# A change to a kernel

A Trainium2 kernel in Tile. Each change is traced through the code before it is run; then its result is given, and at the end why.

## The inputs

From the reference program:

~~~python
D_MODEL = 1024
BATCH = 1
SEQ = 256
DEPTH = 1
N_HEADS_A = 8
HEAD_DIM = 64
N_KV_GROUPS = 2
Q_PER_GROUP = N_HEADS_A // N_KV_GROUPS
D_ATTN = N_HEADS_A * HEAD_DIM
D_KV = N_KV_GROUPS * HEAD_DIM
CMP_BLOCK = 32
CMP_STRIDE = 16
CMP_HIDDEN = 256
SLC_BLOCK = 64
N_SELECT = 16
N_LOCAL = 2
WINDOW = 512
Q_CHUNK = 128
ATTN_SCALE = HEAD_DIM ** -0.5
NEG = -1e30
FORCE_SCORE = 1e4
D_RNN = D_MODEL
N_RNN_BLOCKS = 16
RNN_BLOCK = D_RNN // N_RNN_BLOCKS
CONV_WIDTH = 4
LRU_C = 8.0
D_FF = 4 * D_MODEL
EPS = 1e-6
IN_SIZES = (D_ATTN, D_KV, D_KV, D_KV, D_KV, D_KV, D_KV, N_HEADS_A * 3, D_RNN, D_RNN, D_MODEL, D_MODEL)
IN_SPLITS = tuple(int(v) for v in np.cumsum(IN_SIZES)[:-1])
D_IN = int(sum(IN_SIZES))
NA_HEADS = 8
NB_HEADS = 8
NB_KV_HEADS = 2
GRID_W = 64
NA_KH_MAX = 8
NA_KW = 16
WIN = 128
BLOCK = 128
ROPE_THETA = 10000.0
D_FF_2 = 2816
WIDTH_A = NA_HEADS * HEAD_DIM
WIDTH_BQ = NB_HEADS * HEAD_DIM
WIDTH_BKV = NB_KV_HEADS * HEAD_DIM
_drawn_inputs = setup_inputs
def setup_inputs(seed=0):
    out = dict(first_inputs(seed))
    for name, value in second_inputs(seed + 1).items():
        if name != "x":
            out[name + "_2"] = value
    return out
def setup_inputs(seed=0):
    import zlib
    import numpy as np
    out = dict(_drawn_inputs(seed))
    spreads = {}
    factors = {'norm1_w': 6.506,
     'cmp_pos_k': 8.0,
     'cmp_pos_v': 3.28,
     'conv_b': 3.733,
     'lru_b_a': 8.0,
     'lru_b_i': 8.0,
     'norm2_w': 2.992,
     'ffn1_norm_2': 6.591,
     'mix_norm_2': 8.0,
     'na_rpb_2': 6.469,
     'sink_logit_2': 8.0,
     'ffn2_norm_2': 7.382,
     'final_norm_2': 2.737}
    for name, (base, spread) in spreads.items():
        noise = np.random.default_rng([zlib.crc32(name.encode()), seed]).standard_normal(out[name].shape)
        drawn = base * np.exp(spread * noise) if base else spread * noise
        out[name] = __import__('jax').numpy.asarray(drawn.astype(out[name].dtype))
    for name, factor in factors.items():
        out[name] = (out[name] * factor).astype(out[name].dtype)
    return out
~~~

## The kernel

This version passes the check below. Parts that the changes do not touch are left out, as marked.

~~~python
import numpy as np
import concourse.bacc as bacc
import concourse.bass as bass
import concourse.tile as tile
from concourse import mybir
from concourse.bass_utils import run_bass_kernel_spmd
F32 = mybir.dt.float32
F32R = mybir.dt.float32r
AF = mybir.ActivationFunctionType
ALU = mybir.AluOpType
AX = mybir.AxisListType
P = 128
T = 256
# ... lines 14 to 21 left out
class Plan:
# ... lines 23 to 26 left out
    def add(self, key, name, rows, cols):
# ... lines 28 to 56 left out
def _constants():
# ... lines 58 to 60 left out
    causal = np.zeros((P, 384))
# ... lines 62 to 71 left out
    band = np.abs(q[:, :, None] - np.arange(T)[None, None, :]) <= 128
# ... lines 73 to 100 left out
def _vectors(a):
    parts = [_cols(a["norm1_w"][0])]
# ... lines 103 to 106 left out
    first = np.ascontiguousarray(np.concatenate(parts, 1))
    parts = []
# ... lines 109 to 129 left out
class Prog:
    def __init__(self, nc, tc, ctx_pools, d, dbg=None):
        self.nc, self.tc, self.d, self.dbg = nc, tc, d, dbg
        self.pools = ctx_pools
# ... lines 134 to 137 left out
        for key, name, rows, cols in blocks:
            self.plan.add(key, name, rows, cols)
        self.steps.append((fn, [b[0] for b in blocks]))
# ... lines 141 to 194 left out
    def table(self, group, **kw):
        ins = self.nc.scalar.activation(**kw)
        if not self.groups or self.groups[-1][0] != group:
            self.groups.append((group, []))
        if len(self.groups) > 1:
            for before in self.groups[-2][1]:
                self.behind(ins, before)
        self.groups[-1][1].append(ins)
        return ins
    def ps(self, tag, name):
        return self.pools[tag].tile([P, 512], F32, tag=tag, name=name)
    def big(self, name, dt=F32, shape=(P, 8, T)):
        return self.pools["big"].tile(list(shape), dt, tag="big", name=name)
    def tmp(self, name, dt=F32, n=512, tag="tmp"):
        return self.pools["tmp"].tile([P, n], dt, tag=tag, name=name)
    def small(self, shape, name, dt=F32):
        return self.pools["sm"].tile(list(shape), dt, tag="sm" + str(int(np.prod(shape[1:]))), name=name)
    def mm3(self, out, wh, wl, xh, xl, start, stop, wside=True):
# ... lines 213 to 217 left out
        for r, (a, b) in enumerate(seq):
            mm(out, a, b, start=start and r == 0, stop=stop and r == 2, skip_group_check=True)
    def split2(self, hi, lo, src, scale=1.0):
        nc = self.nc
        if isinstance(scale, float) and scale == 1.0:
            nc.scalar.activation(out=hi, in_=src, func=AF.Copy)
            nc.vector.tensor_tensor(out=lo, in0=src, in1=hi.bitcast(F32), op=ALU.subtract)
        else:
            nc.scalar.activation(out=hi, in_=src, func=AF.Copy, scale=scale)
            nc.vector.scalar_tensor_tensor(out=lo, in0=src, scalar=scale, in1=hi.bitcast(F32), op0=ALU.mult, op1=ALU.subtract)
    def fm(self, tag, name, nk, npair, x, evac, rows=None, cols=None, lead=2, hold=2, after=None, pool="g"):
# ... lines 229 to 231 left out
        def part(p, k0, k1):
            blocks = [((tag, k, n), name, rows(k), cols(n)) for k in range(k0, k1) for n in (2 * p, 2 * p + 1)]
            def fn():
                if k0 == 0:
                    st[p] = self.ps(pool, f"{tag}_{p}")
                b = st[p]
                for k in range(k0, k1):
# ... lines 239 to 242 left out
                if k1 == nk:
# ... lines 244 to 262 left out
def build(nc, tc, d, out, es, dbg=None):
    pools = {}
    def pool(name, bufs, space=None):
        kw = {"space": space} if space is not None else {}
        pools[name] = es.enter_context(tc.tile_pool(name=name, bufs=bufs, **kw))
    pool("raw", 3)
    pool("whi", 5)
    pool("wlo", 5)
# ... lines 271 to 276 stand in the diff
    PS = bass.MemoryType.PSUM
    pool("g", 3, PS)
    pool("s", 2, PS)
    pool("t", 2, PS)
    pool("o", 1, PS)
    G = Prog(nc, tc, pools, d, dbg)
    one = pools["one"]
    V = {}
    S = {}
    def keep(name, shape, dt=F32):
        t = one.tile(list(shape), dt, tag=name, name=name)
        S[name] = t
        return t
# ... lines 290 to 292 left out
    def constants(key, names):
        n = sum(CONST[k].shape[1] for k in names)
        t = one.tile([P, n], F32, tag="cst", name=key)
        o = 0
        for k in names:
            w = CONST[k].shape[1]
            S[k] = t[:, o:o + w]
            o += w
        return nc.sync.dma_start(out=t, in_=d[key])
    def both(name, shape, n=None):
# ... lines 303 to 309 stand in the diff
            nc.tensor.matmul(hb, hot[:, :P], hot, start=True, stop=True)
        warm = G.small((P, 1), "warm")
        nc.vector.memset(warm, 1.0)
        nc.scalar.activation(out=warm, in_=warm, func=AF.Sigmoid)
        ones = keep("ones", (P, 2))
        nc.vector.memset(ones, 1.0)
        nc.vector.memset(keep("mhalf", (P, 2)), -0.5)
        res = G.big("res")
        S["res"] = res
        vec = keep("vec", (P, NVEC))
# ... lines 320 to 326 left out
        vec2 = keep("vec2", (P, NVEC2))
# ... lines 328 to 334 left out
        S["u0h"], S["u0l"] = G.big("u0h", F32R), G.big("u0l", F32R)
        for k in range(8):
            G.split2(S["u0h"][:, k, :], S["u0l"][:, k, :], res[:, k, :], V["norm1"][:, k:k + 1])
    def rstd_of(ss, name, n=2, add=EPS):
        v = G.small((P, n), "v_" + name)
        nc.vector.tensor_scalar(out=v, in0=ss, scalar1=1.0 / D, scalar2=add, op0=ALU.mult, op1=ALU.add)
        r = G.small((P, n), "rs_" + name)
        nc.gpsimd.tensor_tensor(out=r, in0=v, in1=S["mhalf"][:, :n], op=ALU.pow)
# ... lines 343 to 349 stand in the diff
        if scale is None:
            nc.scalar.activation(out=dst, in_=src, func=AF.Square)
        else:
            for k in range(2):
                nc.scalar.activation(out=dst[:, k * T:(k + 1) * T], in_=src[:, k * T:(k + 1) * T], func=AF.Square,
                                     scale=scale[:, k:k + 1])
        if p:
            nc.vector.tensor_tensor(out=S[key], in0=S[key], in1=dst, op=ALU.add)
    def sumsq_cols(keys):
        b = G.ps("t", "ssq_" + keys[0])
        v = b[:, :len(keys) * 4].rearrange("p (a i c) -> p a i c", a=len(keys), i=2)
        for a, key in enumerate(keys):
            nc.vector.tensor_tensor(out=S[key][:, :T], in0=S[key][:, :T], in1=S[key][:, T:], op=ALU.add)
            for i in range(2):
                nc.tensor.matmul(v[:, a, i, :], S[key][:, i * P:(i + 1) * P], S["ones"], start=True, stop=True)
        return v
    def bcast(col, name):
        b = G.ps("t", "bc_" + name)
        for i in range(2):
            nc.tensor.transpose(b[:, i * P:(i + 1) * P], col[:, i:i + 1].to_broadcast([P, P]), S["ident"])
        r = one.tile([P, T], F32, tag="rb_" + name[:1], name="rb_" + name)
        nc.scalar.activation(out=r, in_=b[:, :T], func=AF.Copy)
# ... lines 372 to 374 left out
    def pair(t, p):
        return t[:, 2 * p:2 * p + 2, :]
    def v2(b):
        return b.rearrange("p (k t) -> p k t", k=2)
    def norm_in(key, wkey, acc):
        def nxt(p):
            if p == 0:
                S[key + "h"] = G.big(key + "h", F32R)
                S[key + "l"] = G.big(key + "l", F32R)
            for k in (2 * p, 2 * p + 1):
                G.split2(S[key + "h"][:, k, :], S[key + "l"][:, k, :], S["res"][:, k, :], V[wkey][:, k:k + 1])
            sumsq_acc(acc, p, pair(S["res"], p).rearrange("p k t -> p (k t)"))
# ... lines 387 to 390 left out
    def norm_chain(v, name):
        ss = G.small((P, 2), "ssc" + name)
# ... lines 393 to 395 left out
        S["rb" + name] = bcast(r, name)
    G.step(setup)
    xu = lambda k: (S["u0h"][:, k, :], S["u0l"][:, k, :])
    def norm0():
        G.split_to(5)
        G.load_to(4)
# ... lines 402 to 408 stand in the diff
            if p:
                nc.vector.tensor_tensor(out=S["acc1"], in0=S["acc1"], in1=sq, op=ALU.add)
        norm_fin("acc1", "A")
    def ev_kcvc(p, b):
        S["kcvc"] = b
    def kcvc_fin():
        b = S["kcvc"]
        kv = G.tmp("kv_sb")
        nc.vector.tensor_tensor(out=v2(kv), in0=v2(b), in1=two(S["rbA"]), op=ALU.mult)
        S["cmpA"] = G.big("cmpA", shape=(P, 4, 512))
        src = S["cmpA"][:, 0:2, :].rearrange("p g (k t) -> p g k t", k=2)
        S["cmp_src"] = src
        kv3 = kv.rearrange("p (k t) -> p k t", k=2)
# ... lines 422 to 441 stand in the diff
        G.behind(nc.sync.dma_start(out=S["vec2"], in_=d["vec2"]), G.raw_ins[6])
# ... lines 443 to 448 stand in the diff
        gts = keep("gates", (P, 2, 24))
        hc = G.small((P, 2), "halfcol")
        nc.vector.tensor_scalar(out=hc, in0=S["colA"], scalar1=0.5, scalar2=None, op0=ALU.mult)
        banks = [G.ps("g", f"vg{i}") for i in range(2)]
        for k in range(8):
            wh, wl = G.wt(("vg", k))
            for i in range(2):
                sl = slice(i * P, (i + 1) * P)
                G.mm3(banks[i][:, :280], wh, wl, S["u0h"][:, k, sl], S["u0l"][:, k, sl], k == 0, k == 7, wside=False)
        for i in range(2):
            for br in range(2):
                h, l = (S[key][:, i, br].rearrange("p (u c) -> p u c", u=3)[:, 0:3:2, :] for key in ("vh", "vl"))
                src = banks[i][:, br * P:(br + 1) * P].rearrange("p (g c) -> p g c", g=2)
# ... lines 462 to 467 stand in the diff
        G.plan.close()
    def cmp_x():
        t = G.big("cmpB", F32R, (P, 2, 16, 64))
        S["cxs"] = t
        for kv in range(2):
            h, l = (t[:, kv, :, 32 * a:32 * a + 32].rearrange("p j (g n) -> p g j n", g=2) for a in range(2))
            src = S["cmp_src"][:, :, kv, :].rearrange("p g (n j e) -> p g j n e", n=16, j=8)[:, :, :, :, 0]
            for a in range(2):
                sl = slice(8 * a, 8 * a + 8)
                for g in range(2):
                    G.split2(h[:, g, sl, 0:15], l[:, g, sl, 0:15], src[:, g, :, a:a + 15])
            pos = V["pos"][:, kv, None, :, None].to_broadcast([P, 2, 16, 1])
            G.split2(h[:, :, :, 15:16], l[:, :, :, 15:16], pos)
    def cmp_w1(q):
        kv, j0 = q // 4, 4 * (q % 4)
        def fn():
            if q == 0:
                S["cmph"] = G.ps("t", "cmph")
            b = S["cmph"][:, kv * T:(kv + 1) * T]
            for j in range(j0, j0 + 4):
                w = G.wt(("cw1", kv, j))
                for r in range(2):
                    nc.tensor.matmul(b[:64, :], S["cxs"][:, kv, j, :], w[r], start=j == 0 and r == 0, stop=j == 15 and r == 1,
                                     skip_group_check=True)
            if q == 7:
                hs = G.tmp("cmp_hs")
# ... lines 494 to 496 left out
    def cmp_hT():
        b = G.ps("t", "cmphT")
# ... lines 499 to 503 left out
        hid = keep("cmp_hid", (P, 2, 2, 32))
        b3 = b[:, 0:128].rearrange("p (a c) -> p a c", a=4)
        nc.vector.tensor_copy(hid.rearrange("p a b c -> p (a b) c"), b3)
        pos = S["cmp_hid"].rearrange("p a b c -> p (a b) c")[:, :, 15:16]
        h3 = hid.rearrange("p a b (g n) -> p (a b) g n", g=2)
        for g in range(2):
            nc.vector.tensor_tensor(out=h3[:, :, g, 0:15], in0=h3[:, :, g, 0:15], in1=pos.to_broadcast([P, 4, 15]), op=ALU.add)
    def cmp_fin():
        hid = S["cmp_hid"]
        u = G.tmp("cmp_u")[:, 0:128].rearrange("p (a b c) -> p a b c", a=2, b=2)
        nc.vector.scalar_tensor_tensor(out=u, in0=hid, scalar=0.044715, in1=hid, op0=ALU.mult, op1=ALU.mult)
        nc.vector.scalar_tensor_tensor(out=u, in0=u, scalar=1.0, in1=hid, op0=ALU.add, op1=ALU.mult)
        nc.scalar.activation(out=u, in_=u, func=AF.Tanh, scale=float(np.sqrt(2.0 / np.pi)))
        nc.vector.scalar_tensor_tensor(out=hid, in0=u, scalar=1.0, in1=hid, op0=ALU.add, op1=ALU.mult)
    def cmp_w2():
        hid = S["cmp_hid"]
        rep = G.tmp("cmp_rep")[:, :256].rearrange("p (h r c) -> p h r c", h=2, r=4)
        nc.vector.tensor_copy(rep, hid[:, 1, :, None, :].to_broadcast([P, 2, 4, 32]))
        b = G.ps("t", "cmpo")
        for ht in range(2):
            nc.tensor.matmul(b[:, 0:32], V["w2k"][:, ht, :], hid[:, 0, ht, :], start=ht == 0, stop=ht == 1)
# ... lines 525 to 533 stand in the diff
        t = one.tile([P, 1536], F32R, tag="side", name="vc_parts")
        S["vch"], S["vcl"] = t[:, 0:512], t[:, 512:1024]
        G.split2(S["vch"], S["vcl"], vc, 0.5)
    def gate_cols(j=None):
        g5 = S["gates"].rearrange("p i (s j b) -> p i s j b", s=2, j=4)
        return g5
    def cmp_attn():
# ... lines 541 to 552 stand in the diff
        nc.vector.tensor_tensor(out=t3, in0=t3, in1=mx[:, :, None].to_broadcast([P, 16, 16]), op=ALU.subtract)
        G.table("exp", out=t, in_=t, func=AF.Exp)
        nc.vector.tensor_tensor(out=t, in0=t, in1=S["cmp_ok"], op=ALU.mult)
        sm = G.small((P, 16), "cmpsum")
        nc.vector.tensor_reduce(out=sm, in_=t3, axis=AX.X, op=ALU.add)
        nc.vector.tensor_scalar(out=sm, in0=sm, scalar1=1e-20, scalar2=None, op0=ALU.max)
        rc = G.small((P, 16), "cmprc")
        nc.vector.reciprocal(rc, sm)
        f = G.small((P, 16), "cmpf")
        for i in range(2):
            nc.vector.tensor_tensor(out=f[:, 8 * i:8 * i + 8].rearrange("p (j s) -> p j s", j=4),
                                    in0=rc[:, 8 * i:8 * i + 8].rearrange("p (j s) -> p j s", j=4),
                                    in1=S["gates"][:, i, :].rearrange("p (s j b) -> p j s b", s=2, j=4)[:, :, :, 0], op=ALU.mult)
        nc.vector.tensor_tensor(out=t3, in0=t3, in1=f[:, :, None].to_broadcast([P, 16, 16]), op=ALU.mult)
        pt = G.ps("t", "cmppt")
# ... lines 568 to 585 stand in the diff
            o = slice(i * T, i * T + T)
            for s in range(2):
                nc.tensor.matmul(bs[s][:, o], q(s, i), kh(s), start=True, stop=False, skip_group_check=True)
# ... lines 589 to 637 stand in the diff
            res.append((h, l))
        return res
    def pv(o, pts, v, causal, start, stop):
        for kb in range(2):
            c0, c1 = (0, T) if kb == 0 else (T, 384 if causal else 512)
            q0 = P if (causal and kb) else 0
            for s in range(2):
# ... lines 645 to 674 stand in the diff
            nc.tensor.matmul(o, a[:, j * P:(j + 1) * P], x, start=False, stop=False, skip_group_check=True)
    def nsa_pv(br, j):
        vs = (S["vh"], S["vl"])
        if br == 0 and j % 2 == 0:
            S["o1"] = G.ps("o", f"o1_{j}")
# ... lines 680 to 686 stand in the diff
        pr = keep("rp", (P, 4, 8))
        cc, ta, tb, tc_ = (pr[:, i, :] for i in range(4))
        nc.gpsimd.tensor_scalar(out=ta, in0=V["lam"], scalar1=-1.0, scalar2=None, op0=ALU.mult)
        nc.vector.tensor_tensor(out=tb, in0=ta, in1=V["lam"], op=ALU.min)
        G.table("sigmoid", out=tc_, in_=tb, func=AF.Sigmoid, scale=-1.0)
        G.table("sigmoid", out=tb, in_=tb, func=AF.Sigmoid)
        nc.vector.reciprocal(tc_, tc_)
        nc.gpsimd.tensor_tensor(out=tb, in0=tb, in1=tc_, op=ALU.mult)
        w = G.small((P, 8), "sp_w")
        z = G.small((P, 8), "sp_z")
        z2 = G.small((P, 8), "sp_z2")
        nc.gpsimd.tensor_scalar(out=w, in0=tb, scalar1=2.0, scalar2=None, op0=ALU.add)
# ... lines 699 to 702 left out
        for k in (17, 15, 13, 11, 9, 7, 5, 3, 1):
            nc.gpsimd.tensor_scalar(out=w, in0=w, scalar1=1.0 / k, scalar2=None, op0=ALU.add)
# ... lines 705 to 707 left out
        nc.gpsimd.tensor_tensor(out=cc, in0=w, in1=ta, op=ALU.add)
        S["cc"] = cc
    def ev_xr(p, b):
        if p == 0:
            S["xc"] = G.big("xc")
        xc = S["xc"]
        t2 = G.tmp(f"xr{p}")
        nc.vector.tensor_tensor(out=v2(t2), in0=v2(b), in1=two(S["rbA"]), op=ALU.mult)
        x2 = v2(t2)
        for tt in range(2):
            t = 2 * p + tt
            nc.scalar.activation(out=xc[:, t, :], in_=x2[:, tt, :], func=AF.Identity, scale=V["conv3"][:, t:t + 1],
                                 bias=V["conv_b"][:, t:t + 1])
            for s in range(1, 4):
                nc.vector.scalar_tensor_tensor(out=xc[:, t, s:], in0=x2[:, tt, :T - s], scalar=V[f"conv{3 - s}"][:, t:t + 1],
                                               in1=xc[:, t, s:], op0=ALU.mult, op1=ALU.add)
        if p == 0:
            S["xch"], S["xcl"] = G.big("xc_hi", F32R), G.big("xc_lo", F32R)
        G.split2(pair(S["xch"], p), pair(S["xcl"], p), pair(xc, p))
    def lru(p):
        def fn():
            if p == 0:
                S["ra"], S["rt"] = G.big("ra"), G.big("rt")
            for t in (2 * p, 2 * p + 1):
                b = G.ps("s", f"lru{t}")
# ... lines 733 to 735 left out
                G.table("sigmoid", out=S["ra"][:, t, :], in_=b[:, :T], func=AF.Sigmoid, bias=V["b_a"][:, t:t + 1])
                ig = G.tmp(f"ig{t}")
                G.table("sigmoid", out=ig[:, :T], in_=b[:, T:], func=AF.Sigmoid, bias=V["b_i"][:, t:t + 1])
                nc.scalar.activation(out=S["rt"][:, t, :], in_=S["ra"][:, t, :], func=AF.Tanh, scale=S["cc"][:, t:t + 1])
# ... lines 740 to 742 left out
    def ev_gr(p, b):
        if p == 0:
            S["rg"] = G.big("rg")
        nc.vector.tensor_tensor(out=pair(S["rg"], p), in0=v2(b), in1=two(S["rbA"]), op=ALU.mult)
    def rnn_exp():
        for p in range(4):
            for t in (2 * p, 2 * p + 1):
                G.table("exp", out=S["ra"][:, t, :], in_=S["ra"][:, t, :], func=AF.Exp, scale=S["cc"][:, t:t + 1])
            sq = G.tmp(f"asq{p}")
            nc.scalar.activation(out=v2(sq), in_=pair(S["ra"], p), func=AF.Square)
            nc.vector.scalar_tensor_tensor(out=pair(S["rt"], p), in0=v2(sq), scalar=1.0, in1=pair(S["rt"], p), op0=ALU.add,
                                           op1=ALU.mult)
    def rnn_sqrt():
        for h in range(2):
            sl = slice(4 * h, 4 * h + 4)
            G.table("sqrt", out=S["rt"][:, sl, :], in_=S["rt"][:, sl, :], func=AF.Sqrt, scale=-1.0)
    def rnn_bt():
        for p in range(4):
            nc.vector.tensor_tensor(out=pair(S["xc"], p), in0=pair(S["xc"], p), in1=pair(S["rt"], p), op=ALU.mult)
    def rnn_gelu():
        for h in range(2):
            sl = slice(4 * h, 4 * h + 4)
            G.table("gelu", out=S["rg"][:, sl, :], in_=S["rg"][:, sl, :], func=AF.Gelu_apprx_tanh)
    def rnn_scan(p):
        sl = slice(2 * p, 2 * p + 2)
        if p == 0:
            S["rnh"] = G.big("rnn_hi", F32R)
            S["rnl"] = G.big("rnn_lo", F32R)
        for t in (2 * p, 2 * p + 1):
            nc.vector.tensor_tensor_scan(S["xc"][:, t, :], S["ra"][:, t, :], S["xc"][:, t, :], 0.0, ALU.mult, ALU.add)
        nc.vector.tensor_tensor(out=S["rg"][:, sl, :], in0=S["xc"][:, sl, :], in1=S["rg"][:, sl, :], op=ALU.mult)
        G.split2(S["rnh"][:, sl, :], S["rnl"][:, sl, :], S["rg"][:, sl, :])
    def ev_tanh(key):
        def ev(p, b):
            if p == 0:
                S[key] = G.big(key)
            t = pair(S[key], p)
# ... lines 780 to 794 stand in the diff
        G.step(lambda: nsa_T(br, j))
        if br:
            G.step(lambda: nsa_cmp_pv(j))
        G.step(lambda: nsa_pv(br, j))
        if br:
            G.step(lambda: nsa_out(j))
    def fm1(tag, cols, p, ev, pool="g"):
# ... lines 802 to 804 left out
        def fn():
            b = G.ps(pool, f"{tag}{p}")
# ... lines 807 to 813 left out
    ga, gb = ev_tanh("tga"), ev_tanh("tgb")
# ... lines 815 to 818 left out
    def merge(tag, wa, wb, ka, kb, xa, xb, rows_a, rows_b):
        done = []
        def mm(p, sfx, nk, x, key):
            b = G.ps("g", f"{tag}{sfx}{p}")
# ... lines 823 to 827 left out
            t = pair(S[key], p)
            nc.vector.scalar_tensor_tensor(out=t, in0=t, scalar=1.0, in1=v2(b), op0=ALU.add, op1=ALU.mult)
        def fin(p):
            if tag + "h" not in S:
                S[tag + "h"] = G.big(tag + "h", F32R)
                S[tag + "l"] = G.big(tag + "l", F32R)
            t = pair(S["tga"], p)
            nc.vector.tensor_tensor(out=t, in0=t, in1=pair(S["tgb"], p), op=ALU.add)
            G.split2(pair(S[tag + "h"], p), pair(S[tag + "l"], p), t)
        def branch(p, sfx):
            w, nk, x, rows = ((wa, ka, xa, rows_a), (wb, kb, xb, rows_b))[sfx == "b"]
# ... lines 839 to 842 left out
            done.append(p)
        return branch
    m1 = merge("m1", "w_up_attn", "w_up_rnn", 4, 8, lambda k: (S["aoh"][:, k, :], S["aol"][:, k, :]),
               lambda k: (S["rnh"][:, k, :], S["rnl"][:, k, :]), paired, plain)
    PARTS_1 = {
# ... lines 848 to 850 left out
        "xr": lambda p: fm1("xr", 1304, p, ev_xr), "ga": lambda p: fm1("ga", 3352, p, ga), "gr": lambda p: fm1("gr", 2328, p, ev_gr),
        "gb": lambda p: fm1("gb", 4376, p, gb), "cw": cmp_w1, "lru": lru, "scan": lambda p: G.step(lambda: rnn_scan(p)),
        "ma": lambda p: m1(p, "a"), "mb": lambda p: m1(p, "b"), "at": lambda n: [take() for _ in range(n)]}
    STEPS_1 = {"norm": norm0, "kv_fin": kcvc_fin, "cst": set_consts, "prep": rnn_prep, "cmp_x": cmp_x, "cmp_hT": cmp_hT, "cmp_fin": cmp_fin, "cmp_w2": cmp_w2, "cmp_attn": cmp_attn,
               "exp": rnn_exp, "sqrt": rnn_sqrt, "bt": rnn_bt, "gelu": rnn_gelu}
# ... lines 856 to 884 left out
        def part(p, k0, k1, post=None):
# ... lines 886 to 938 left out
        def part(p, k0, k1, side, post=None):
# ... lines 940 to 1018 left out
    def ev_ka(p, b):
# ... lines 1020 to 1026 left out
        put_k(lambda s: S["kah"][:, s, 2 * p:2 * p + 2, :], S["kal"][p], v2(t))
    def rope_tile(name, b, scale):
        t = G.tmp("rt" + name)[:, :T]
        nc.scalar.activation(out=t, in_=b, func=AF.Copy, scale=scale)
        rb = G.ps("t", "rot" + name)
        nc.tensor.matmul(rb[:, :T], S["rot"], t, start=True, stop=True)
        u = G.tmp("ru" + name)[:, :T]
        nc.vector.tensor_tensor(out=u, in0=rb[:, :T], in1=S["cossin"][:, 1, :], op=ALU.mult)
        nc.vector.tensor_tensor(out=t, in0=t, in1=S["cossin"][:, 0, :], op=ALU.mult)
        nc.vector.tensor_tensor(out=t, in0=t, in1=u, op=ALU.add)
        return t
    def ev_qb(p, b):
        if p == 0:
            S["qb"] = G.big("qb", F32R, (P, 2, 4, T))
        for k in range(2):
            j = 2 * p + k
            put_q(lambda s: S["qb"][:, s, j, :], rope_tile(f"q{j}", b[:, k * T:(k + 1) * T], 0.125))
    def z2(tag, c, p, ev, cols=None, ks=(0, 8), post=None):
        cols = cols or (lambda n: [(c + n * P, P)])
        k0, k1 = ks
        def fn():
            if k0 == 0:
                S[tag, p] = G.ps("g", f"{tag}{p}")
            b = S[tag, p]
            for k in range(k0, k1):
# ... lines 1052 to 1055 left out
            if k1 == 8:
                if post:
                    post()
                ev(p, b)
        G.step(fn, [((tag, k, n), W2, [(k * P, P)], cols(n)) for k in range(k0, k1) for n in (2 * p, 2 * p + 1)])
    def va():
# ... lines 1062 to 1068 left out
        banks = [[G.ps(("g", "s")[c], f"va{i}{c}") for c in range(2)] for i in range(2)]
        for k in range(8):
            xh, xl = x3(k)
            for c in range(2):
                wh, wl = G.wt(("va", k, c))
                for i in range(2):
                    sl = slice(i * P, (i + 1) * P)
                    G.mm3(banks[i][c][:, :320], wh, wl, xh[:, sl], xl[:, sl], k == 0, k == 7, wside=False)
        for i in range(2):
            col = S["colA"][:, i:i + 1]
            b0, b1 = (banks[i][c][:, :320].rearrange("p (h c) -> p h c", c=64) for c in range(2))
            for u, j0, nh, src in ((0, 0, 3, b0[:, 0:5:2]), (1, 0, 2, b0[:, 1:5:2]), (1, 2, 2, b1[:, 0:3:2]), (0, 3, 1, b1[:, 1:2])):
                h, l = (S[key][:, i, j0:j0 + nh, 128 * u:128 * u + 64] for key in ("vah", "val"))
                G.split2(h, l, src, col)
            h, l = (S[key][:, i].rearrange("p (u c) -> p u c", u=3)[:, 0:3:2, :] for key in ("vbh", "vbl"))
            G.split2(h, l, b1[:, 3:5], col)
    def kb():
        bk = G.ps("g", "kb")
        for k in range(8):
            xh, xl = x3(k)
# ... lines 1089 to 1098 stand in the diff
            nm = G.small((P, 4), "nm" + nm_)
            nc.vector.tensor_scalar(out=nm, in0=mx, scalar1=-1.0, scalar2=None, op0=ALU.mult)
            def fin(sm):
                f = G.small((P, 4), "f" + nm_)
# ... lines 1103 to 1109 stand in the diff
        sk = S["sink"].rearrange("p (s j) -> p s j", s=2)[:, :, j:j + 1].to_broadcast([P, 2, 2])
        def post(mx):
            m3 = mx.rearrange("p (s i) -> p s i", s=2)
            nc.vector.tensor_tensor(out=m3, in0=m3, in1=sk, op=ALU.max)
            nm = G.small((P, 4), "nm" + nm_)
            nc.vector.tensor_scalar(out=nm, in0=mx, scalar1=-1.0, scalar2=None, op0=ALU.mult)
            es = G.small((P, 4), "es" + nm_)
            nc.vector.tensor_tensor(out=es.rearrange("p (s i) -> p s i", s=2), in0=nm.rearrange("p (s i) -> p s i", s=2), in1=sk,
                                    op=ALU.add)
            nc.scalar.activation(out=es, in_=es, func=AF.Exp)
            def fin(sm):
                nc.vector.tensor_tensor(out=es, in0=es, in1=sm, op=ALU.add)
                f = G.small((P, 4), "f" + nm_)
# ... lines 1123 to 1132 stand in the diff
        if kind == "a":
            vs = (S["vah"], S["val"])
            pv(o, pts, lambda a, s, kb: vs[a][:, kb, j, 64 * s:64 * s + 128], False, True, True)
        else:
            vs = (S["vbh"], S["vbl"])
            pv(o, pts, lambda a, s, kb: vs[a][:, kb, 64 * s:64 * s + 128], False, True, True)
        if j == 0:
            S[f"y{kind}h"], S[f"y{kind}l"] = both("y" + kind, (4, T))
        if j % 2 == 1:
            G.split2(pair(S[f"y{kind}h"], j // 2), pair(S[f"y{kind}l"], j // 2), v2(S["o2"]))
    def ev_g2(key):
        def ev(p, b):
            if p == 0:
                S[key] = G.big(key + "2")
            t = pair(S[key], p)
            nc.vector.scalar_tensor_tensor(out=t, in0=v2(b), scalar=0.5, in1=two(S["rbA"]), op0=ALU.mult, op1=ALU.mult)
# ... lines 1149 to 1152 left out
    for n_, u_ in enumerate(attn2):
        queue2.append(("s", u_))
        if n_:
            queue2.append(("t", attn2[n_ - 1]))
    queue2.append(("t", attn2[-1]))
    def take2():
        kind, (br, j) = queue2.pop(0)
        if kind == "s":
            G.step(lambda: (na_scores if br == "a" else gq_scores)(j))
        else:
            G.step(lambda: b2_tail(br, j))
# ... lines 1164 to 1166 left out
    PARTS_2 = {
        "qs": lambda p: z2("qa", 0, p, ev_qa, ks=(0, 6)), "qe": lambda p: z2("qa", 0, p, ev_qa, ks=(6, 8), post=None if p else mix_fin),
        "ka": lambda p: z2("ka", 512, p, ev_ka),
        "qb": lambda p: z2("qb", 1536, p, ev_qb, lambda n: [(1536 + n * 64, 64), (1792 + n * 64, 64)]),
        "ga": lambda p: z2("ga2", 2304, p, g2a), "gb": lambda p: z2("gb2", 3328, p, g2b),
        "ma": lambda p: m2(p, "a"), "mb": lambda p: m2(p, "b"), "at": lambda n: [take2() for _ in range(n)]}
    STEPS_2 = {
        "va": (va, [(("va", k, c), W2, [(k * P, P)], ([(1024, 320)], [(1344, 192), (2176, 128)])[c]) for k in range(8) for c in range(2)]),
        "kb": (kb, [(("kb", k), W2, [(k * P, P)], [(2048, 128)]) for k in range(8)])}
# ... lines 1176 to 1182 left out
    out_proj("wo2", "w_out_2", xof("m2"), 0.5, norm_in("u4", "ffn2", "acc1"))
    def to_tok():
        ht = G.big("h_tok", shape=(P, 2, D))
        S["htok"] = ht
        fw = G.big("fw", shape=(P, D))
        S["fw"] = fw
        nc.gpsimd.dma_start(out=fw, in_=d["rows"][0, 8:8 + D].partition_broadcast(P))
        for i in range(2):
            for hh in range(2):
                b = G.ps("t", f"htok{i}{hh}")
# ... lines 1193 to 1199 left out
    def last(hh, k0, k1):
        c0, w = PARTS[hh]
        end = k1 == 22
        def fn():
# ... lines 1204 to 1208 left out
            for k, i in ([(k, i) for i in range(2) for k in range(k0, k1)] if end else [(k, i) for k in range(k0, k1) for i in range(2)]):
                wh, wl = ws[k] if end else G.wt(("ld", hh, k))
                sl = slice(i * P, (i + 1) * P)
# ... lines 1212 to 1240 left out
        for k0, k1 in ((0, 2), (2, 6), (6, 10), (10, 14), (14, 18), (18, 22)):
            last(hh, k0, k1)
    return G, S
def run_steps(G, dump=None):
# ... lines 1245 to 1252 left out
    def dram(name, shape, kind="ExternalInput"):
        return nc.dram_tensor(name, shape, F32, kind=kind).ap()
# ... lines 1255 to 1286 left out
~~~

## The check

Each version is built for the chip and then run in the instruction-level simulator with its race detector on. The run must end, and the outputs must be finite and agree with the reference within bounds. A version can fail by a data race, a semaphore race, a deadlock, NaN or inf, wrong values, a read of memory that it has not written, or a refusal by the build. The simulator fills memory that was never written with NaN and refuses most reads of bytes that still belong to an earlier tile. Tile gives a tile its slot at its first write; tiles of one tag take their slots in the order in which the code first writes them, while other ready work may be reordered; a deadlock over slots is found when the kernel is built.

## Change 1, to the kernel above

~~~diff
--- before.py
+++ after.py
@@ -271,6 +271,7 @@
     pool("big", 12)
     pool("tmp", 3)
     pool("att", 2)
+    pool("half", 2)
     pool("rr", 5)
     pool("one", 1)
     pool("sm", 4)
@@ -303,7 +304,7 @@
         t = G.big(name, F32R, (P, 2) + tuple(shape))
         return t[:, 0], t[:, 1]
     def setup():
-        hot = keep("hot", (P, 512))
+        hot = G.tmp("hot")
         nc.vector.memset(hot, 1.0)
         hb = G.ps("t", "hot")
         for _ in range(3):
@@ -343,7 +344,7 @@
         return r
     def sumsq_acc(key, p, src, scale=None):
         if p == 0:
-            S[key] = pools["att"].tile([P, 512], F32, tag="att", name=key)
+            S[key] = pools["half"].tile([P, 512], F32, tag="half", name=key)
             dst = S[key]
         else:
             dst = G.tmp(f"{key}_{p}")
@@ -402,7 +403,7 @@
         G.behind(nc.sync.dma_start(out=keep("ident", (P, P)), in_=d["ident"]), G.raw_ins[4])
         for p in range(4):
             if p == 0:
-                S["acc1"] = pools["att"].tile([P, 512], F32, tag="att", name="acc1")
+                S["acc1"] = pools["half"].tile([P, 512], F32, tag="half", name="acc1")
             sq = G.tmp(f"sq{p}") if p else S["acc1"]
             ins = nc.scalar.activation(out=v2(sq), in_=pair(S["res"], p), func=AF.Square)
             G.behind(ins, G.hi_ins[5])
@@ -422,20 +423,32 @@
         for g in range(2):
             nc.gpsimd.dma_start(out=src[0:64, g], in_=kv3[64 * g:64 * g + 64])
             nc.gpsimd.dma_start(out=src[64:128, g, :, 0:T - 1], in_=kv3[64 * g:64 * g + 64, :, 1:T])
+    HALF = (slice(0, 64), slice(64, 128))
+    def put_q(q, t):
+        for s in range(2):
+            own, other = HALF[s], HALF[1 - s]
+            nc.scalar.activation(out=q(s)[own], in_=t[own], func=AF.Copy)
+            nc.vector.tensor_tensor(out=q(s)[other], in0=t[own], in1=q(s)[own].bitcast(F32), op=ALU.subtract)
+    def put_k(kh, kl, t):
+        for s in range(2):
+            own, other = HALF[s], HALF[1 - s]
+            nc.scalar.activation(out=kh(s)[own], in_=t[own], func=AF.Copy)
+            nc.scalar.activation(out=kh(s)[other], in_=t[own], func=AF.Copy)
+            nc.vector.tensor_tensor(out=kl[own], in0=t[own], in1=kh(s)[own].bitcast(F32), op=ALU.subtract)
     def ev_q(p, b):
         if p == 0:
-            S["qh"], S["ql"] = both("q_1", (4, T))
+            S["q"] = G.big("q_1", F32R, (P, 2, 4, T))
         t = G.tmp(f"q{p}")
         nc.vector.scalar_tensor_tensor(out=v2(t), in0=v2(b), scalar=0.125, in1=two(S["rbA"]), op0=ALU.mult, op1=ALU.mult)
-        G.split2(pair(S["qh"], p), pair(S["ql"], p), v2(t))
+        put_q(lambda s: S["q"][:, s, 2 * p:2 * p + 2, :], v2(t))
     def ev_k(p, b):
         t = G.big("k_1", F32R, (P, 2048))
-        S["kh"], S["kl"] = (t[:, 512 * a:512 * a + 512].rearrange("p (b t) -> p b t", b=2) for a in range(2))
-        S["pch"], S["pcl"] = t[:, 1024:1280], t[:, 1280:1536]
-        S["kch"], S["kcl"] = t[:, 1536:1568], t[:, 1568:1600]
+        S["kh"] = t[:, 0:1024].rearrange("p (s b t) -> p s b t", s=2, b=2)
+        S["kl"] = t[:, 1024:1536].rearrange("p (b t) -> p b t", b=2)
+        S["pch"], S["pcl"] = t[:, 1536:1792], t[:, 1792:2048]
         t = G.tmp("k_sb")
         nc.vector.tensor_tensor(out=v2(t), in0=v2(b), in1=two(S["rbA"]), op=ALU.mult)
-        G.split2(S["kh"], S["kl"], v2(t))
+        put_k(lambda s: S["kh"][:, s], S["kl"], v2(t))
     W1 = "w_in"
     def set_consts():
         G.load_to(6)
@@ -443,6 +456,7 @@
         G.behind(constants("cst1", CONST_1), G.raw_ins[6])
     def vg():
         t = G.big("v_1", F32R, (P, 2048))
+        S["kc"] = t[:, 1536:1600].rearrange("p (s c) -> p s c", s=2)
         S["vh"], S["vl"] = (t[:, 768 * a:768 * a + 768].rearrange("p (i b c) -> p i b c", i=2, b=2) for a in range(2))
         for v in (S["vh"], S["vl"]):
             nc.gpsimd.memset(v[:, :, :, 64:128].bitcast(F32), 0.0)
@@ -462,6 +476,12 @@
                 G.split2(h, l, src, S["colA"][:, i:i + 1])
             nc.scalar.activation(out=gts[:, i, :], in_=banks[i][:, 256:280], func=AF.Tanh, scale=hc[:, i:i + 1])
         nc.vector.tensor_scalar(out=gts, in0=gts, scalar1=1.0, scalar2=0.5, op0=ALU.add, op1=ALU.mult)
+        S["gA"], S["gB"] = keep("gateA", (P, 4, 6)), keep("gateB", (P, 4, 2))
+        g = gts.rearrange("p i (s j b) -> p i j s b", s=2, j=4)
+        ga = S["gA"].rearrange("p j (s e) -> p j s e", s=2)
+        for e, i, br in ((0, 0, 1), (1, 0, 2), (2, 1, 1)):
+            nc.gpsimd.tensor_copy(ga[:, :, :, e], g[:, i, :, :, br])
+        nc.gpsimd.tensor_copy(S["gB"], g[:, 1, :, :, 2])
     def vg_step():
         G.plan.close()
         G.step(vg, [(("vg", k), W1, [(k * P, P)], [(896, P), (1152, 152)]) for k in range(8)])
@@ -525,9 +545,10 @@
         for ht in range(2):
             nc.tensor.matmul(b[:, 64:128], rep[:, ht].rearrange("p r c -> p (r c)"), V["w2v"][:, ht, :],
                              start=ht == 0, stop=ht == 1, skip_group_check=True)
-        kc = G.small((P, 32), "kc")
-        nc.vector.tensor_tensor(out=kc, in0=b[:, 0:32], in1=S["kcmask"], op=ALU.mult)
-        G.split2(S["kch"], S["kcl"], kc, 0.5)
+        kc = b[:, 0:32].rearrange("p (s n) -> p s n", s=2)
+        kl = G.small((P, 32), "kcl").rearrange("p (s n) -> p s n", s=2)
+        G.split2(S["kc"][:, :, 0:16], kl, kc, 0.5)
+        nc.vector.tensor_tensor(out=S["kc"][:, :, 16:32], in0=kl, in1=S["kcmask"].rearrange("p (s n) -> p s n", s=2), op=ALU.mult)
         vc = G.tmp("vc")
         nc.vector.tensor_tensor(out=vc.rearrange("p (s c) -> p s c", s=8), in0=b[:, None, 64:128].to_broadcast([P, 8, 64]),
                                 in1=S["vcmask"][:, :, None].to_broadcast([P, 8, 64]), op=ALU.mult)
@@ -541,12 +562,16 @@
         b = G.ps("s", "cmps")
         for i in range(2):
             for j in range(4):
-                o = i * 128 + j * 32
-                sl = slice(i * P, (i + 1) * P)
-                for r, (a, c) in enumerate(((S["qh"], S["kch"]), (S["ql"], S["kch"]), (S["qh"], S["kcl"]))):
-                    nc.tensor.matmul(b[:, o:o + 32], a[:, j, sl], c, start=r == 0, stop=r == 2, skip_group_check=True)
+                for s in range(2):
+                    o = i * 256 + j * 64 + s * 32
+                    nc.tensor.matmul(b[:, o:o + 32], S["q"][:, s, j, i * P:(i + 1) * P], S["kc"][:, s, :], start=True, stop=True,
+                                     skip_group_check=True)
         t = G.tmp("cmpt", n=256)
-        nc.vector.tensor_tensor(out=t, in0=b[:, 0:256], in1=S["cmp_add"], op=ALU.add)
+        b3 = b.rearrange("p (a u n) -> p a u n", u=2, n=16)
+        nc.vector.tensor_tensor(out=t.rearrange("p (a n) -> p a n", n=16), in0=b3[:, :, 0, :],
+                                in1=S["cmp_add"].rearrange("p (a n) -> p a n", n=16), op=ALU.add)
+        nc.vector.tensor_tensor(out=t.rearrange("p (a n) -> p a n", n=16), in0=t.rearrange("p (a n) -> p a n", n=16),
+                                in1=b3[:, :, 1, :], op=ALU.add)
         t3 = t.rearrange("p (a n) -> p a n", n=16)
         mx = G.small((P, 16), "cmpm")
         nc.vector.tensor_reduce(out=mx, in_=t3, axis=AX.X, op=ALU.max)
@@ -568,18 +593,6 @@
         for i in range(2):
             nc.tensor.transpose(pt[:, i * P:(i + 1) * P], t[:, i * P:(i + 1) * P], S["ident"])
         G.split2(S["pch"], S["pcl"], pt[:, :T])
-    HALF = (slice(0, 64), slice(64, 128))
-    def put_q(q, t):
-        for s in range(2):
-            own, other = HALF[s], HALF[1 - s]
-            nc.scalar.activation(out=q(s)[own], in_=t[own], func=AF.Copy)
-            nc.vector.tensor_tensor(out=q(s)[other], in0=t[own], in1=q(s)[own].bitcast(F32), op=ALU.subtract)
-    def put_k(kh, kl, t):
-        for s in range(2):
-            own, other = HALF[s], HALF[1 - s]
-            nc.scalar.activation(out=kh(s)[own], in_=t[own], func=AF.Copy)
-            nc.scalar.activation(out=kh(s)[other], in_=t[own], func=AF.Copy)
-            nc.vector.tensor_tensor(out=kl[own], in0=t[own], in1=kh(s)[own].bitcast(F32), op=ALU.subtract)
     def scores2(name, q, kh, kl):
         bs = [G.ps("s", f"S{name}{s}") for s in range(2)]
         for i in range(2):
@@ -589,49 +602,27 @@
             for s in range(2):
                 nc.tensor.matmul(bs[s][:, o], q(s, i)[HALF[s]], kl[HALF[s]], start=False, stop=True, skip_group_check=True)
         return bs
-    def scores(name, q, k, ncol):
-        bs = [G.ps("s", f"S{name}{s}") for s in range(2)]
-        for i, (o, k0, k1) in enumerate(ncol):
-            for r, (a, c) in enumerate(((0, 0), (1, 0), (0, 1))):
-                for s in range(2):
-                    nc.tensor.matmul(bs[s][:, o:o + k1 - k0], q(a, s, i), k(c, s, k0, k1), start=r == 0, stop=r == 2,
-                                     skip_group_check=True)
-        return bs
-    def softmax(name, bs, ncol, mask, post):
-        t = pools["att"].tile([P, 2, 512], F32, tag="att", name="att" + name)
-        mx = G.small((P, 4), "mx" + name)
-        for s in range(2):
-            for i, (o, k0, k1) in enumerate(ncol):
-                w = k1 - k0
-                nc.vector.tensor_tensor_reduce(out=t[:, s, o:o + w], in0=bs[s][:, o:o + w], in1=mask(s, i, w), scale=1.0,
-                                               scalar=-3e38, op0=ALU.add, op1=ALU.max, accum_out=mx[:, 2 * s + i:2 * s + i + 1])
+    def softmax(name, segs, post):
+        n = len(segs)
+        mx = G.small((P, n), "mx" + name)
+        for c, (t, b, mask) in enumerate(segs):
+            nc.vector.tensor_tensor_reduce(out=t, in0=b, in1=mask, scale=1.0, scalar=-3e38, op0=ALU.add, op1=ALU.max,
+                                           accum_out=mx[:, c:c + 1])
         nm, fin = post(mx)
-        sm = G.small((P, 4), "sm" + name)
-        for s in range(2):
-            for i, (o, k0, k1) in enumerate(ncol):
-                w = k1 - k0
-                c = 2 * s + i
-                G.table("exp", out=t[:, s, o:o + w], in_=t[:, s, o:o + w], func=AF.Exp, bias=nm[:, c:c + 1],
-                        accum_out=sm[:, c:c + 1])
+        sm = G.small((P, n), "sm" + name)
+        for c, (t, b, mask) in enumerate(segs):
+            G.table("exp", out=t, in_=t, func=AF.Exp, bias=nm[:, c:c + 1], accum_out=sm[:, c:c + 1])
         f = fin(sm)
-        for s in range(2):
-            for i, (o, k0, k1) in enumerate(ncol):
-                w = k1 - k0
-                c = 2 * s + i
-                nc.vector.tensor_scalar(out=t[:, s, o:o + w], in0=t[:, s, o:o + w], scalar1=f[:, c:c + 1], scalar2=None,
-                                        op0=ALU.mult)
-        return t
-    def probs_T(name, t, ncol):
+        for c, (t, b, mask) in enumerate(segs):
+            nc.vector.tensor_scalar(out=t, in0=t, scalar1=f[:, c:c + 1], scalar2=None, op0=ALU.mult)
+    def probs_T(name, tiles):
         res = []
         for s in range(2):
             pt = G.ps("t", f"pt{name}{s}")
-            n = 0
-            for kb in range(2):
-                for i, (o, k0, k1) in enumerate(ncol):
-                    if kb * P >= k1:
-                        continue
-                    nc.tensor.transpose(pt[:, n:n + P], t[:, s, o + kb * P:o + (kb + 1) * P], S["ident"])
-                    n += P
+            ts = tiles(s)
+            n = len(ts) * P
+            for e, t in enumerate(ts):
+                nc.tensor.transpose(pt[:, e * P:(e + 1) * P], t, S["ident"])
             h = pools["rr"].tile([P, 512], F32R, tag="rr", name=f"pth{name}{s}")
             l = pools["rr"].tile([P, 512], F32R, tag="rr", name=f"ptl{name}{s}")
             G.split2(h[:, :n], l[:, :n], pt[:, :n])
@@ -645,30 +636,51 @@
                 for r, (a, x) in enumerate(((0, 0), (1, 0), (0, 1))):
                     nc.tensor.matmul(o[:, q0:T], v(a, s, kb), pts[s][x][:, c0:c1], start=start and kb + s + r == 0,
                                      stop=stop and kb + s == 2 and r == 2, skip_group_check=True)
-    CAUSAL = ((0, 0, 128), (128, 0, 256))
-    FULL = ((0, 0, 256), (256, 0, 256))
-    def nsa_scores(br, j):
-        nm_ = f"n{br}{j}"
-        qs = (S["qh"], S["ql"])
-        ks = (S["kh"], S["kl"])
-        bs = scores(nm_, lambda a, s, i: qs[a][64 * s:64 * s + 64, j, i * P:(i + 1) * P],
-                    lambda a, s, k0, k1: ks[a][64 * s:64 * s + 64, br, k0:k1], CAUSAL)
+    def nsa_scores(u, j):
+        nm_ = f"n{u}{j}"
+        kh, kl, n = S["kh"], S["kl"], 3 if u == 0 else 1
+        qs = lambda s, i: S["q"][:, s, j, i * P:(i + 1) * P]
+        if u == 0:
+            bs = [G.ps("s", f"S{nm_}{s}") for s in range(2)]
+            parts = [(lambda s: bs[s][:, 0:T], 0, lambda k: k[:, :, 0:P]), (lambda s: bs[s][:, T:2 * T], 1, lambda k: k[:, 0, :])]
+        else:
+            b = G.ps("s", f"S{nm_}")
+            parts = [(lambda s: b[:, s * T:s * T + T], 1, lambda k: k[:, 1, :])]
+        for o, i, keys in parts:
+            for s in range(2):
+                nc.tensor.matmul(o(s), qs(s, i), keys(kh[:, s]), start=True, stop=False, skip_group_check=True)
+            for s in range(2):
+                nc.tensor.matmul(o(s), qs(s, i)[HALF[s]], keys(kl)[HALF[s]], start=False, stop=True, skip_group_check=True)
+        first, second = S["causal"][:, 0:P], S["causal"][:, P:3 * P]
+        if u == 0:
+            t = pools["att"].tile([P, 2, 512], F32, tag="att", name="att" + nm_)
+            segs = [(t[:, s, o:o + w], bs[s][:, o:o + w], m) for s in range(2)
+                    for o, w, m in ((0, P, first), (P, P, first), (T, T, second))]
+            g = S["gA"][:, j]
+        else:
+            t = pools["half"].tile([P, 2, T], F32, tag="half", name="att" + nm_)
+            segs = [(t[:, s], b[:, s * T:s * T + T], second) for s in range(2)]
+            g = S["gB"][:, j]
         def post(mx):
-            nm = G.small((P, 4), "nm" + nm_)
+            nm = G.small((P, 2 * n), "nm" + nm_)
             nc.vector.tensor_scalar(out=nm, in0=mx, scalar1=-1.0, scalar2=None, op0=ALU.mult)
             def fin(sm):
                 nc.vector.tensor_scalar(out=sm, in0=sm, scalar1=1e-20, scalar2=None, op0=ALU.max)
-                f = G.small((P, 4), "f" + nm_)
+                f = G.small((P, 2 * n), "f" + nm_)
                 nc.vector.reciprocal(f, sm)
-                g = S["gates"].rearrange("p i (s j b) -> p s i j b", s=2, j=4)[:, :, :, j, br + 1]
-                nc.vector.tensor_tensor(out=f.rearrange("p (s i) -> p s i", s=2), in0=f.rearrange("p (s i) -> p s i", s=2),
-                                        in1=g, op=ALU.mult)
+                nc.vector.tensor_tensor(out=f, in0=f, in1=g, op=ALU.mult)
                 return f
             return nm, fin
-        t = softmax(nm_, bs, CAUSAL, lambda s, i, w: S["causal"][:, 0:128] if i == 0 else S["causal"][:, 128:384], post)
-        S["at" + nm_] = t
+        softmax(nm_, segs, post)
+        S[f"at{u}{j}"] = t
     def nsa_T(br, j):
-        S[f"pt{br}{j}"] = probs_T(f"n{br}{j}", S[f"atn{br}{j}"], CAUSAL)
+        a = S[f"at0{j}"]
+        if br == 0:
+            tiles = lambda s: [a[:, s, 0:P], a[:, s, T:T + P], a[:, s, T + P:2 * T]]
+        else:
+            w = S[f"at1{j}"]
+            tiles = lambda s: [a[:, s, P:T], w[:, s, 0:P], w[:, s, P:T]]
+        S[f"pt{br}{j}"] = probs_T(f"n{br}{j}", tiles)
     def nsa_cmp_pv(j):
         o = S["o1"][:, (j % 2) * T:(j % 2) * T + T]
         for a, x in ((S["vch"], S["pch"]), (S["vcl"], S["pch"]), (S["vch"], S["pcl"])):
@@ -680,7 +692,7 @@
         o = S["o1"][:, (j % 2) * T:(j % 2) * T + T]
         pv(o, S[f"pt{br}{j}"], lambda a, s, kb: vs[a][:, kb, br, 64 * s:64 * s + 128], True, br == 0, br == 1)
     def nsa_out(j):
-        S["aoh"], S["aol"] = S["qh"], S["ql"]
+        S["aoh"], S["aol"] = S["q"][:, 0], S["q"][:, 1]
         if j % 2 == 1:
             G.split2(pair(S["aoh"], j // 2), pair(S["aol"], j // 2), v2(S["o1"]))
     def rnn_prep():
@@ -780,15 +792,15 @@
             nc.vector.tensor_tensor(out=t, in0=v2(b), in1=two(S["rbA"]), op=ALU.mult)
             nc.scalar.activation(out=t, in_=t, func=AF.Tanh, scale=0.5)
         return ev
-    attn = [(br, j) for j in range(4) for br in range(2)]
     queue = []
-    for n_, u_ in enumerate(attn):
-        queue.append(("s", u_))
-        if n_:
-            queue.append(("t", attn[n_ - 1]))
-    queue.append(("t", attn[-1]))
+    for j_ in range(4):
+        queue.append(("s", 0, j_))
+        if j_:
+            queue.append(("t", 1, j_ - 1))
+        queue += [("s", 1, j_), ("t", 0, j_)]
+    queue.append(("t", 1, 3))
     def take():
-        kind, (br, j) = queue.pop(0)
+        kind, br, j = queue.pop(0)
         if kind == "s":
             G.step(lambda: nsa_scores(br, j))
             return
@@ -1089,10 +1101,14 @@
             wh, wl = G.wt(("kb", k))
             G.mm3(bk[:, :T], wh, wl, xh, xl, k == 0, k == 7)
         put_k(lambda s: S["kbh"][:, s, :], S["kbl"], rope_tile("k", bk[:, :T], 1.0))
+    def full_softmax(name, bs, mask, post):
+        t = pools["att"].tile([P, 2, 512], F32, tag="att", name="att" + name)
+        softmax(name, [(t[:, s, i * T:i * T + T], bs[s][:, i * T:i * T + T], mask(s, i)) for s in range(2) for i in range(2)], post)
+        return t
     def na_scores(j):
         nm_ = f"a{j}"
         bs = scores2(nm_, lambda s, i: S["qa"][:, s, j, i * P:(i + 1) * P], lambda s: S["kah"][:, s, j, :], S["kal"][j // 2][:, j % 2, :])
-        def mask(s, i, w):
+        def mask(s, i):
             e = 2 if i == 0 else 0
             return S["nab"][j // 2][:, 2 * (j % 2) + s, e:e + 4, :].rearrange("p e j -> p (e j)")
         def post(mx):
@@ -1103,7 +1119,7 @@
                 nc.vector.reciprocal(f, sm)
                 return f
             return nm, fin
-        S["at" + nm_] = softmax(nm_, bs, FULL, mask, post)
+        S["at" + nm_] = full_softmax(nm_, bs, mask, post)
     def gq_scores(j):
         nm_ = f"b{j}"
         bs = scores2(nm_, lambda s, i: S["qb"][:, s, j, i * P:(i + 1) * P], lambda s: S["kbh"][:, s, :], S["kbl"])
@@ -1123,10 +1139,11 @@
                 nc.vector.reciprocal(f, es)
                 return f
             return nm, fin
-        S["at" + nm_] = softmax(nm_, bs, FULL, lambda s, i, w: S["band"][:, i * T:(i + 1) * T], post)
+        S["at" + nm_] = full_softmax(nm_, bs, lambda s, i: S["band"][:, i * T:(i + 1) * T], post)
     def b2_tail(kind, j):
         nm_ = f"{kind}{j}"
-        pts = probs_T(nm_, S["at" + nm_], FULL)
+        t = S["at" + nm_]
+        pts = probs_T(nm_, lambda s: [t[:, s, i * T + kb * P:i * T + (kb + 1) * P] for kb in range(2) for i in range(2)])
         if j % 2 == 0:
             S["o2"] = G.ps("o", f"o2_{nm_}")
         o = S["o2"][:, (j % 2) * T:(j % 2) * T + T]
~~~

### Trace

1. The hunks, in diff order.
 - Pools: `pool("half", 2)` is added.
 - `hot` moves from `keep` to the `tmp` tag.
 - `acc1` and the `sumsq_acc` tiles move from tag `att` to tag `half`.
 - `HALF`, `put_q` and `put_k` move up. `S["q"]` is one (P,2,4,T) big tile. `k_1` is re-cut: kh 0:1024, kl 1024:1536, pch 1536:1792, pcl 1792:2048.
 - `vg`: `S["kc"]` lies in `v_1` at 1536:1600; `gateA` (P,4,6) and `gateB` (P,4,2) are added.
 - `cmp_w2`: hi and masked lo are placed side by side in `kc`.
 - `cmp_attn`: 16 matmuls of 32 columns over a whole `s` bank, then two adds.
 - `scores` is removed; `softmax` and `probs_T` take lists.
 - `nsa_scores(u, j)`: u=0 has two `s` banks, u=1 one. `nsa_T` reads both tiles, and `nsa_out` writes into `S["q"]`.
 - The queue is rebuilt, and block 2 uses `full_softmax`.

2. Space. `half` adds 2 × 2048 = 4096 bytes, and `hot` gives back 2048. `gateA` is 96 bytes and `gateB` 32. The growth is a little over 2 KiB. The total cannot be formed, because the weight tiles and several `one` tiles are left out.

3. Does `half` run out of slots? `acc1` ends with `norm_fin`. `att` n1j is written in `nsa_scores(1, j)` and last read in `nsa_T(1, j)`. The queue is s00, s10, t00, s01, t10, s11, t01, s02, t11 and so on: 16 entries, in the same order as before. t10 precedes s11, so one narrow n1j tile is live at a time. On `att`, at00 is live until t10 and at01 starts at s01, so two are live; s02 comes after t10. Two slots hold them. `hot` in `tmp` dies after its three matmuls. No cycle.

4. Query and key layout. `put_q` gives q(s) = hi in half s and lo in the other half. `put_k` gives kh(s) = hi in both halves and kl = lo in the own half. A 128-row matmul q(s)·kh(s) yields qh·kh + ql·kh, and the half-row one adds qh·kl. The algebra is complete. In `put_q` both SBUF inputs of the subtract start in the `own` half, so the same-quadrant condition holds. `k_1` ends at 2048 exactly.

5. `kc`. `v_1` holds vh and vl in 0:1536, so 1536:1600 is free. `S["kc"][:, :, 0:16]` is written by `split2` and 16:32 by the masked product, all before `cmp_attn` reads 32 columns. That needs `vg` before `cmp_w2`; the schedule is left out. The PSUM source supplies only one input per vector instruction. Half s against the masked lo columns gives qh·kl only, provided the mask is 0/1 by half (its definition is left out).

6. `cmp_attn` columns. o = i·256 + j·64 + s·32: first 0, a middle one i=0, j=2, s=1 at 160, last 480:512. The view `p (a u n)` has a = 8i+2j+s, which is the old order of 16-column blocks. Each matmul is `start=True, stop=True`, so clearing the bank's bits harms nothing: no later matmul adds there. Closed by `start=True, stop=True`.

7. Gates and segments. For u=0 the segments per s are (branch 0, i=0), (branch 1, i=0), (branch 0, i=1). `gateA` entries e are (i=0, br 1), (i=0, br 2), (i=1, br 1), where gate index 0 is the compressed branch. They match. `gateB` takes i=1, br 2 in order (j, s), matching the two segments of u=1. `nsa_T` for br=1 lists a[P:T], w[0:P], w[P:T], which is kb0/i0, kb0/i1, kb1/i1, the order `pv` slices at 0:256 and 256:384.

8. `nsa_scores`, u=0, PSUM. `o(s)` is `bs[s][:, 0:T]`, then `bs[s][:, T:2*T]`. Sequence in bank 0: start on 0:256, accumulate on 0:256, start on 256:512, accumulate on 256:512. The first pair is finished before the second start, and s=1 has its own bank. Sound. The moving operand `k[:, :, 0:P]` is [128,2,128] against a 256-column output; the counts agree, and the Trainium skill does not say whether a builder compares ranks.

9. `nsa_scores`, u=1, PSUM. `b = G.ps("s", f"S{nm_}")` is one bank and `o(s)` is `b[:, s * T:s * T + T]`. The loops emit, for j=0:
 - M1: s=0, 128 rows, columns 0:256, `start=True`. Bits of 0:256 set, data qh·kh + ql·kh.
 - M2: s=1, 128 rows, columns 256:512, `start=True`.
 - M3: s=0, 64 rows, columns 0:256, `start=False`.
 - M4: s=1, 64 rows, columns 256:512, `start=False`.
 Does M2 disturb the open group of M1? The Trainium skill's PSUM page states that a `first_mm` matmul clears the written bits over the whole 2 KiB bank in the quadrants it writes, and that two groups open at once there cannot both use it. M2 writes all 128 partitions, so it clears the bits of 0:256. M3 then finds them clear and overwrites: columns 0:256 hold only qh·kl. M4 finds its bits set by M2 and adds correctly.

10. Is anything hiding this? `skip_group_check=True` is on all four, so the check it names is switched off. TensorE matmuls complete in program order, so M2 stands between M1 and M3. The same happens for j=1, 2, 3.

11. Effect. For s=0, queries 128..255, window branch, the score shrinks to a product with the residual of k. After `causal` and `Exp` the weights are nearly uniform over the allowed keys. The result is finite: masked entries still go to zero and the sum is positive. It is scaled by `gateB`, enters `pts` for br=1, then `S["o1"]`, `aoh` and the output. Four of eight heads lose their window attention on half the tokens.

12. A second fault in the same lines: M3 uses rows 0:64 and M4 rows 64:128, both into one bank. The skill states that different row tiles writing one bank × quadrant can collide, and that queue order alone does not prevent it. The removed `scores` and the kept `scores2` give each s its own bank. Whether the simulator reports this between two TensorE writes is not shown.

13. Remaining places. `nsa_out(1)` writes `S["q"][:, s, 0:2]` after s00..s11 have read those pairs. `full_softmax` covers the same four segments per tile, and `b2_tail` keeps the kb, i order.

14. Weighing. The cleared bits in step 9 are certain on every emitted schedule and give finite wrong scores. The row-tile conflict is timing-dependent and ranks second. The unseen step order and space total rank lower. Forecast: the run ends with wrong values.

Verdict before the run: it gives wrong values (chance of passing: 4 in 100).

### Result

The version failed with a data race.

~~~text
PsumBankConflict: PSUM bank conflict (core 0): PE WRITE(Sn10_1169) and the earlier PE WRITE(Sn10_1169) both use PSUM bank 4, partitions 0-31, and nothing orders them: the earlier instruction is PE instruction #624 and engine PE is only synchronized with PE instructions through #585. PSUM collision: two Tensor Engine matmuls from different row tiles (stationary operands at SBUF partitions 0 and 64, tiling mode 64x128) write the same PSUM bank quadrant (partitions 0-127 and 0-127) without ordering. The PE array runs different row tiles of one tiling mode concurrently; on trn2 this is NRT error 1004 (PSUM_COLLISION) at 4 or more fp32 columns per matmul and silently wrong sums at 1-2 columns.
Prior Instruction I-1172 :  PE Matmult out=[dt.float32@Sn10_1169_set:[[512, 128], [1, 256]]] in=[dt.float32r@k_1_452_set+1280:[[2048, 64], [1, 256]], dt.float32r@q_1_311_set+128:[[2048, 64], [1, 128]]] start_tensor_calc=False stop_tensor_calc=True tile_size=(64, 128) tile_position=(0, 0) 
Current Instruction I-1173 :  PE Matmult out=[dt.float32@Sn10_1169_set+256:[[512, 128], [1, 256]]] in=[dt.float32r@k_1_452_set+132352:[[2048, 64], [1, 256]], dt.float32r@q_1_311_set+132224:[[2048, 64], [1, 128]]] start_tensor_calc=False stop_tensor_calc=True tile_size=(64, 128) tile_position=(64, 0)  update:S[PE_49]+=4
~~~

## Trying a fix

Step 12 found it: Sn10_1169 is the single bank of `nsa_scores(1, 0)`. I-1172 is M3, tile_position (0, 0), columns from 0; I-1173 is M4, (64, 0), columns from 256. One bank per s separates them and also cures step 9.

~~~diff
--- before.py
+++ after.py
@@ -645,6 +645,6 @@
             parts = [(lambda s: bs[s][:, 0:T], 0, lambda k: k[:, :, 0:P]), (lambda s: bs[s][:, T:2 * T], 1, lambda k: k[:, 0, :])]
         else:
-            b = G.ps("s", f"S{nm_}")
-            parts = [(lambda s: b[:, s * T:s * T + T], 1, lambda k: k[:, 1, :])]
+            b = [G.ps("s", f"S{nm_}{s}") for s in range(2)]
+            parts = [(lambda s: b[s][:, 0:T], 1, lambda k: k[:, 1, :])]
         for o, i, keys in parts:
             for s in range(2):
@@ -660,5 +660,5 @@
         else:
             t = pools["half"].tile([P, 2, T], F32, tag="half", name="att" + nm_)
-            segs = [(t[:, s], b[:, s * T:s * T + T], second) for s in range(2)]
+            segs = [(t[:, s], b[s][:, 0:T], second) for s in range(2)]
             g = S["gB"][:, j]
         def post(mx):
~~~

Each s now starts and finishes its group in its own bank, so no two row tiles of one tiling mode share a bank and no start clears the other half's bits. Pool `s` has two slots; u=1 takes both after the reduces of u=0 have read them, as the old `scores` did, so no cycle appears. PSUM and SBUF totals stay. The unseen step order, the mask layout of `kc` and other code not yet reached by the run remain the main risks. Chance of passing: 86 in 100.

The patched version passed the check.

The pass confirms that one bank per half removes the report, and that two `s` banks per call build without a deadlock. No run tested separately that step 9's overwrite is gone, and the patched version was not run on a chip. It cures the fault and gives up the change's single score bank for u=1, so that call now needs both slots of pool `s`. The narrow `half` tile and the merged segments stay. The printed code shows no other place to mend.

## Why change 1 failed

The deciding rule is in the message and in the Trainium skill's PSUM page: different row tiles must not write one bank × quadrant at the same time, and disjoint columns do not help. A chip is exposed too: the skill measured error 1004 at 4 or more fp32 columns, and here there are 256. Before the change, `scores` protected these lines with `bs[s]`, one bank per half.

The trace in hindsight. Step 14 chose the wrong fault. Step 12 had named the exact pair, but step 14 called the conflict "timing-dependent" and ranked it second, as if the race had to show itself in timing. The check runs a race detector, which reports accesses that nothing orders. M3 and M4 are adjacent, and the printed loops put no wait between them, so the report came at `nsa_scores(1, 0)`, before outputs were compared. That also answers step 12's open question: the simulator does report this between two TensorE writes.

Step 9 stands as an argument, but the run stopped before its wrong values could be compared. Of the deciding steps, 8, 9 and 12 hold.

To carry over. When a change packs two matmul outputs into one PSUM bank, compare the start partitions of their contracted operands: 64-row matmuls at partitions 0 and 64 are different row tiles. If they are of one tiling mode, write the same quadrant of the bank and nothing but queue order stands between them, the race detector reports them, whichever columns they write. Check in the same pass whether the second group's `start=True` falls while the first is still open.
